# A change to a kernel

A Trainium2 kernel in Tile. Each change is traced through the code before it is run; then its result is given, and at the end why.

## The inputs

From the reference program:

~~~python
D_MODEL = 1024
BATCH = 1
SEQ = 2048
DEPTH = 1
DEC_BATCH = 8
DEC_SEQ = 4
PAST_LEN = 8192
PAGE_SIZE = 128
HEAD_DIM = 64
N_HEADS = 8
N_KV_HEADS = 2
GROUP = N_HEADS // N_KV_HEADS
ATTN_DIM = N_HEADS * HEAD_DIM
KV_DIM = N_KV_HEADS * HEAD_DIM
WINDOW = 128
BLOCK = WINDOW
ROPE_THETA = 500000.0
ROPE_DIM = HEAD_DIM // 4
CONV_DIM = D_MODEL // 2
CONV_WIDTH = 31
FFN_DIM = -(-8 * D_MODEL // (3 * 256)) * 256
RMS_EPS = 1e-6
LN_EPS = 1e-5
NEG_INF = -1e30
IN_SIZES = (ATTN_DIM, KV_DIM, KV_DIM, CONV_DIM, CONV_DIM, D_MODEL, D_MODEL)
IN_COLS = sum(IN_SIZES)
IN_SPLITS = tuple(int(s) for s in np.cumsum(IN_SIZES)[:-1])
kernel_name = "hybrid_conformer_conv_swa_sink_decoder_step"
_first_inputs = setup_inputs
_narrow_inputs = setup_inputs
~~~

The reference program's inputs, by name, type and shape:

~~~text
x_prompt: float32 [1, 2048, 1024]
x_sample: float32 [8, 4, 1024]
state_k_win: float32 [1, 8, 128, 2, 64]
state_v_win: float32 [1, 8, 128, 2, 64]
state_conv: float32 [1, 8, 30, 512]
c_prompt: float32 [1, 1024]
c_sample: float32 [8, 1024]
norm1_g: float32 [1, 1024]
norm2_g: float32 [1, 1024]
w_ada: float32 [1, 1024, 6144]
b_ada: float32 [1, 6144]
w_in: float32 [1, 1024, 3840]
sinks: float32 [1, 8]
w_attn_o: float32 [1, 512, 1024]
conv_w: float32 [1, 31, 512]
conv_b: float32 [1, 512]
conv_ln_g: float32 [1, 512]
conv_ln_b: float32 [1, 512]
w_conv_o: float32 [1, 512, 1024]
w_out: float32 [1, 1024, 1024]
w_ffn_in: float32 [1, 1024, 5632]
w_ffn_out: float32 [1, 2816, 1024]
final_norm_g: float32 [1024]
~~~

## The kernel

This version passes the check below. Parts that the changes do not touch are left out, as marked.

~~~python
from contextlib import ExitStack
import numpy as np
import concourse.bass as bass
import concourse.tile as tile
from concourse import mybir
from concourse._compat import with_exitstack
F32 = mybir.dt.float32
F32R = mybir.dt.float32r
AF = mybir.ActivationFunctionType
ALU = mybir.AluOpType
AX = mybir.AxisListType
D = 1024
T = 2048
NB_S = 8
S_LEN = 4
NS = NB_S * S_LEN
PAST = 8192
HD = 64
WIN = 128
CD = 512
CW = 31
FF = 2816
KD = D // 128
KC = CD // 128
KF = FF // 128
RMS_EPS = 1e-6
LN_EPS = 1e-5
NEG = -1e30
Q0, K0, V0, GA0, GB0, TA0, TC0 = 0, 512, 640, 768, 1280, 1792, 2816
GROUPS = [
# ... lines 31 to 33 left out
SLOT = 1056
VROWS = [("b_ada", 48), ("norm1_g", 8), ("norm2_g", 8), ("conv_b", 4), ("conv_ln_g", 4), ("conv_ln_b", 4)]
def host_constants():
    f = np.float32
    inv = (f(500000.0) ** (-np.arange(0, 16, 2, dtype=f) / f(16))).astype(f)
    pos = np.concatenate([np.arange(T, dtype=f), np.tile(PAST + np.arange(S_LEN, dtype=f), NB_S)]).astype(f)
# ... lines 40 to 66 left out
class Timed:
    def __init__(self, eng, cost):
        self.eng, self.cost, self.t = eng, cost, 0.0
    def __getattr__(self, name):
        f = getattr(self.eng, name)
        def call(*args, **kw):
            self.t += self.cost(name, args, kw)
            return f(*args, **kw)
        return call
def free_size(ap):
    n = 1
    for d in ap.shape[1:]:
        n *= d
    return n
def dve_cost(name, args, kw):
    n = free_size(kw["in_"] if name == "tensor_reduce" else kw["out"] if "out" in kw else args[0])
    if name == "memset":
        return n / 0.96 / 2
    if name == "reciprocal":
        n *= 8
    if name == "scalar_tensor_tensor":
        n += 65
    return (n + 60) / 0.96
def pe_cost(name, args, kw):
    if name == "transpose":
        return 109.0
    rhs = args[2]
    n = free_size(rhs)
    if rhs.dtype == F32:
        return 4 * max(n, 128) / 2.4
    return max(n, 256) / 2.4 + 2.6
class Builder:
    def __init__(self, ctx, tc, a, o):
        self.tc, self.nc, self.a, self.o = tc, tc.nc, a, o
        self.V = Timed(self.nc.vector, dve_cost)
        self.T = Timed(self.nc.tensor, pe_cost)
        P = bass.MemoryType.PSUM
        self.big = ctx.enter_context(tc.tile_pool(name="big", bufs=30))
        self.tmpp = ctx.enter_context(tc.tile_pool(name="tmpp", bufs=11))
        self.wrp = ctx.enter_context(tc.tile_pool(name="wrp", bufs=3))
        self.wpp = ctx.enter_context(tc.tile_pool(name="wpp", bufs=4))
        self.const = ctx.enter_context(tc.tile_pool(name="const", bufs=1))
        self.small = ctx.enter_context(tc.tile_pool(name="small", bufs=2))
        self.pmm = ctx.enter_context(tc.tile_pool(name="pmm", bufs=4, space=P))
        self.pss = ctx.enter_context(tc.tile_pool(name="pss", bufs=2, space=P))
        self.ptt = ctx.enter_context(tc.tile_pool(name="ptt", bufs=2, space=P))
        self.xT_d = [[self.dram(f"xT{g}_{f}", (128, GROUPS[g]["w"])) for f in range(KD)] for g in range(2)]
        self.gate_d = [[self.dram(f"gate{g}_{m}", (128, GROUPS[g]["w"])) for m in range(16)] for g in range(2)]
        self.tasks = []
# ... lines 116 to 118 left out
        self.bg = []
        self.plan = []
        self.raws, self.units = [], []
    def dram(self, name, shape):
        return self.nc.dram_tensor(name, shape, F32, kind="Internal").ap()
    def slot(self, name, w=SLOT, dt=F32):
        return self.big.tile([128, w], dt, tag="s", name=name)
    def tmp(self, name, w=512, dt=F32):
        return self.tmpp.tile([128, w], dt, tag="tmp", name=name)
    def mm(self):
        return self.pmm.tile([128, 512], F32, tag="mm", name="mm")
    def ps(self):
        return self.pss.tile([128, 512], F32, tag="ps", name="ps")
    def pt(self):
        return self.ptt.tile([128, 512], F32, tag="pt", name="pt")
    def add_unit(self, key, fill):
        self.plan.append((key, fill))
    def w_dma(self):
        i = len(self.raws)
        if i < self.n_boot:
            raw = self.slot("wr0", 1024)
        else:
            raw = self.wrp.tile([128, 1024], F32, tag="wr", name="wr")
        self.plan[i][1](raw)
        self.raws.append(raw)
    def w_conv(self):
        i = len(self.units)
        raw = self.raws[i]
        hi = self.wpp.tile([128, 1024], F32R, tag="wh", name="wh")
        lo = self.wpp.tile([128, 1024], F32R, tag="wl", name="wl")
        self.nc.scalar.activation(out=hi, in_=raw, func=AF.Copy)
        eng = self.V if i < self.n_boot else self.nc.gpsimd
        eng.tensor_tensor(out=lo, in0=raw, in1=hi.bitcast(F32), op=ALU.subtract)
        self.raws[i] = None
        self.units.append((hi, lo))
    NBUF = 4
    def w_prefetch(self):
        n = len(self.plan)
        while True:
            if len(self.raws) < min(n, max(self.n_raw, len(self.units) + 3)):
                self.w_dma()
            elif len(self.units) < min(n, self.done + self.NBUF) and len(self.units) < len(self.raws):
                self.w_conv()
            else:
                return
    def w_next(self, key):
        i = self.used
        assert self.plan[i][0] == key, (self.plan[i][0], key)
        self.used += 1
        self.w_prefetch()
        u = self.units[i]
        self.units[i] = None
        return u
    def w_done(self, n=1):
        self.done += n
        self.w_prefetch()
    def build_plan(self):
        nc, a = self.nc, self.a
        def cols(w, c0):
            def fill(raw):
                nc.sync.dma_start(out=raw.rearrange("p (k m) -> p k m", k=8),
                                  in_=w[:, c0:c0 + 128].rearrange("(k p) m -> p k m", p=128))
            return fill
        def qcols(j):
            def fill(raw):
                r = raw.rearrange("p (k m) -> p k m", k=8)
                for s, h in ((0, j), (1, 4 + j)):
                    nc.sync.dma_start(out=r[:, :, s * 64:s * 64 + 64],
                                      in_=a["w_in"][:, h * 64:h * 64 + 64].rearrange("(k p) m -> p k m", p=128))
            return fill
        def half(w, c0):
            def fill(raw):
                nc.sync.dma_start(out=raw.rearrange("p (k m) -> p k m", k=4),
                                  in_=w[:, c0:c0 + 256].rearrange("(k p) m -> p k m", p=128))
            return fill
        def ahalf(c0):
            def fill(raw):
                r = raw.rearrange("p (k m) -> p k m", k=4)
                for s in range(2):
                    nc.sync.dma_start(out=r[s * 64:s * 64 + 64],
                                      in_=a["w_attn_o"][s * 256:s * 256 + 256, c0:c0 + 256].rearrange("(j d) m -> d j m", d=64))
            return fill
        def rows(w, r0):
            def fill(raw):
                nc.sync.dma_start(out=raw, in_=w[r0:r0 + 128, :])
            return fill
        def ada(q, u):
            def fill(raw):
                nc.sync.dma_start(out=raw.rearrange("p (k m) -> p k m", k=2),
                                  in_=a["w_ada"][u * 256:u * 256 + 256, q * 512:q * 512 + 512].rearrange("(k p) m -> p k m", p=128))
            return fill
        w_in, ffi, ffo = a["w_in"], a["w_ffn_in"], a["w_ffn_out"]
        late = [(q, u) for q in range(4, 12) for u in range(4)]
        def add_in(key):
            fills = {"gb": lambda i: cols(w_in, GB0 + i * 128), "ga": lambda i: cols(w_in, GA0 + i * 128),
                     "k": lambda i: cols(w_in, K0), "v": lambda i: cols(w_in, V0), "q": qcols,
                     "gate": lambda i: cols(w_in, TA0 + i * 128)}
            self.add_unit(key, fills[key[0]](key[2]))
        order = self.in_order(0)
        for q in (2, 0):
            for u in range(4):
                self.add_unit(("ada", q, u), ada(q, u))
        for key in order[:2]:
            add_in(key)
        for q in (3, 1):
            for u in range(4):
                self.add_unit(("ada", q, u), ada(q, u))
        for key in order[2:4]:
            add_in(key)
        self.n_boot = len(self.plan)
        for g in range(2):
            for n, key in enumerate(self.in_order(g)):
                if g == 1 or n >= 4:
                    add_in(key)
                if g == 0 and n >= 4:
                    q, u = late.pop(0)
                    self.add_unit(("ada", q, u), ada(q, u))
            for m in range(4):
                self.add_unit(("ao", g, m), ahalf(m * 256))
                while late and g == 0 and (m < 3 or late):
                    q, u = late.pop(0)
                    self.add_unit(("ada", q, u), ada(q, u))
                    if m < 3 and len(late) % 2 == 0:
                        break
            for m in range(4):
                self.add_unit(("co", g, m), half(a["w_conv_o"], m * 256))
            for m in range(8):
                self.add_unit(("wo", g, m), cols(a["w_out"], m * 128))
            for key in self.ffn_order():
                if key[0] == "G1":
                    f = key[1]
                    self.add_unit(("fg", g, f), cols(ffi, f * 128))
                    self.add_unit(("fu", g, f), cols(ffi, FF + f * 128))
                else:
                    for f in (2 * key[1], 2 * key[1] + 1):
                        self.add_unit(("fo", g, f), rows(ffo, f * 128))
        self.used = self.done = self.n_raw = 0
    def in_order(self, g):
        out = []
        for i in (0, 1):
            out += [("gb", g, i), ("ga", g, i)]
        out += [("k", g, 0), ("v", g, 0)] + [("q", g, j) for j in range(4)]
        for i in (2, 3):
            out += [("gb", g, i), ("ga", g, i)]
        return out + [("gate", g, m) for m in range(16)]
    def ffn_order(self):
        out = [("G1", 0), ("G1", 1)]
        for p in range(1, KF // 2):
            out += [("G1", 2 * p), ("G2", p - 1), ("G1", 2 * p + 1)]
        return out + [("G2", KF // 2 - 1)]
    def step(self, gens, i=0):
        try:
            return next(gens[i])
        except StopIteration:
            gens.pop(i)
            return 1
    def pump(self, slack=2500):
        if self.tasks and self.T.t >= self.task_t:
            self.task_t = max(self.task_t, self.T.t - 3000) + self.task_dt
            self.step(self.tasks)
        self.V.t = max(self.V.t, self.T.t - 4000)
        i = 0
        while i < len(self.soon):
            if self.step(self.soon, i) is None:
                i += 1
        i = 0
        while i < len(self.bg) and self.V.t < self.T.t + slack:
            if self.step(self.bg, i) is None:
                i += 1
    def drain(self, tasks=True):
        while (tasks and self.tasks) or self.bg:
            if tasks and self.tasks:
                self.step(self.tasks)
            i = 0
            while i < len(self.bg):
                if self.step(self.bg, i) is None:
                    i += 1
        self.V.t = self.T.t
    def run(self, gen):
        for _ in gen:
            pass
    def gemm(self, ps, cw, terms, hi_first=False):
        n = len(terms)
        mms = []
        for wh, wl, xh, xl in terms:
            mms += [(0, wh, xh), (1, wh, xl), (0, wl, xh)]
        if hi_first:
            mms.sort(key=lambda t: t[0])
        for i, (_, w, x) in enumerate(mms):
            self.T.matmul(ps[:, :cw], w, x, start=(i == 0), stop=(i == 3 * n - 1))
    def gemm_tile(self, unit, act, c0, cw, nk=8, mo=0, hi_first=False):
        wh = unit[0].rearrange("p (k m) -> p k m", k=nk)
        wl = unit[1].rearrange("p (k m) -> p k m", k=nk)
        ps = self.mm()
        s = slice(mo * 128, mo * 128 + 128)
        self.gemm(ps, cw, [(wh[:, k, s], wl[:, k, s], act[k][0][:, c0:c0 + cw], act[k][1][:, c0:c0 + cw]) for k in range(nk)],
                  hi_first)
        return ps
    def gemm_group(self, keys, act, g, evac, hi_first=False, ready=None):
        units = [self.w_next(k) for k in keys]
        evs = [evac(k) for k in keys]
        chunks = GROUPS[g]["chunks"]
        for n, (c0, cw) in enumerate(chunks):
            while ready is not None and ready() < c0 + cw:
                self.step(self.bg)
            for u, ev in zip(units, evs):
                ps = self.gemm_tile(u, act, c0, cw, hi_first=hi_first)
                ev(ps, c0, cw)
                self.pump()
                if n == len(chunks) - 1:
                    self.w_done()
    def sample_cols(self, g, c0, cw):
        if g == 1 and c0 + cw == GROUPS[1]["w"]:
            return cw - NS, True
        return cw, False
    def bview(self, ap):
        return ap.rearrange("p (b t) -> p b t", t=S_LEN)
    def bvec(self, m, f):
        return m[:, f, 1:9].unsqueeze(2).to_broadcast([128, NB_S, S_LEN])
    def params(self):
        nc, a = self.nc, self.a
        c = self.const
        crow = self.slot("crow", 1024)
        nc.sync.dma_start(out=crow[0:1], in_=a["c_prompt"])
        nc.sync.dma_start(out=crow[1:9], in_=a["c_sample"])
        self.ident = c.tile([128, 128], F32, name="ident")
        nc.sync.dma_start(out=self.ident, in_=a["ident"])
        self.ones = c.tile([128, 128], F32, name="ones")
        self.V.memset(self.ones, 1.0)
        self.mean_d = c.tile([128, 1], F32, name="mean_d")
        self.V.memset(self.mean_d, 1.0 / D)
        self.mean_c = c.tile([128, 1], F32, name="mean_c")
        self.V.memset(self.mean_c, 1.0 / CD)
        self.mhalf = c.tile([128, 1], F32, name="mhalf")
        self.V.memset(self.mhalf, -0.5)
        ps = self.pt()
        for k in range(KD):
            self.T.transpose(ps[:, k * 9:k * 9 + 9], crow[:9, k * 128:k * 128 + 128], self.ident[:9, :9])
        cT = c.tile([128, KD, 9], F32, name="cT")
        nc.scalar.activation(out=cT.rearrange("p k b -> p (k b)"), in_=ps[:, :72], func=AF.Silu)
        self.cs2 = c.tile([128, KD, 18], F32R, name="cs2")
        self.V.tensor_copy(self.cs2[:, :, :9], cT)
        self.V.tensor_tensor(out=self.cs2[:, :, 9:], in0=cT, in1=self.cs2[:, :, :9].bitcast(F32), op=ALU.subtract)
        self.mods = {n: c.tile([128, KD, 9], F32, name=f"mod_{n}") for n in self.MODN}
    def params_vec(self):
        nc, a, c = self.nc, self.a, self.const
        rows = self.slot("vrows", 128)
        r0 = 0
        self.vec = c.tile([128, 76], F32, name="vec")
        self.voff = {}
        for name, n in VROWS:
            nc.sync.dma_start(out=rows[r0:r0 + n], in_=a[name].rearrange("o (n p) -> (o n) p", p=128))
            self.voff[name] = r0
            r0 += n
        ps = self.pt()
        self.T.transpose(ps[:, :r0], rows[:r0, :], self.ident[:r0, :r0])
        self.V.tensor_copy(self.vec, ps[:, :r0])
    def params2(self):
        nc, a, c = self.nc, self.a, self.const
        self.cw = c.tile([128, KC, CW], F32, name="cw")
        wr = self.slot("cwr", CD)
        nc.sync.dma_start(out=wr[:CW], in_=a["conv_w"][0])
        ps = self.pt()
        for i in range(KC):
            self.T.transpose(ps[:, i * CW:(i + 1) * CW], wr[:CW, i * 128:i * 128 + 128], self.ident[:CW, :CW])
        self.V.tensor_copy(self.cw.rearrange("p i w -> p (i w)"), ps[:, :KC * CW])
        self.sink = c.tile([128, 8], F32, name="sink")
        nc.sync.dma_start(out=self.sink, in_=a["sinks"][0].partition_broadcast(128))
        self.mask = c.tile([128, 256], F32, name="mask")
        nc.sync.dma_start(out=self.mask, in_=a["mask"][0])
        self.sink_s = c.tile([128, 2], F32, name="sink_s")
        for v in range(2):
            for j in range(4):
                nc.sync.dma_start(out=self.sink_s[j * 32:j * 32 + 32, v:v + 1],
                                  in_=a["sinks"][0, v * 4 + j:v * 4 + j + 1].partition_broadcast(32))
        self.kg = c.tile([128, 128 + SLOT], F32, name="kg")
        nc.gpsimd.memset(self.kg[:, :128], 0.0)
        self.uh = c.tile([128, KC, CW - 1], F32, name="uh")
        nc.gpsimd.memset(self.uh, 0.0)
        self.us = c.tile([128, KC, NS], F32, name="us")
        self.vz = []
        for i in range(3):
            t = c.tile([128, 2, 3, 64], F32R, name=f"vz{i}")
            nc.gpsimd.memset(t.bitcast(F32), 0.0)
            self.vz.append(t)
    def v(self, name, i):
        r = self.voff[name] + i
        return self.vec[:, r:r + 1]
    MODN = ("B1", "A1", "G1", "B2", "A2", "G2")
    def ada_unit(self, q, u):
        nc = self.nc
        w = self.w_next(("ada", q, u))
        wh, wl = (t.rearrange("p (k m) -> p k m", k=2) for t in w)
        if u == 0:
            self.ada_ps = self.mm()
        ps = self.ada_ps
        for k in range(2):
            c = self.cs2[:, 2 * u + k, :]
            self.T.matmul(ps[:18], c, wh[:, k], start=(u == 0 and k == 0), stop=False)
            self.T.matmul(ps[:18], c, wl[:, k], start=False, stop=(u == 3 and k == 1))
        self.w_done()
        if u == 0:
            self.ada_flush()
        if u < 3:
            return
        row = self.tmp("arow")
        self.V.tensor_copy(row[:18], ps[:18])
        def tail():
            pt = self.pt()
            for i in range(4):
                self.T.transpose(pt[:, i * 18:i * 18 + 18], row[:18, i * 128:i * 128 + 128], self.ident[:18, :18])
            n, f0 = self.MODN[q // 2], (q % 2) * 4
            dst = self.mods[n][:, f0:f0 + 4]
            p3 = pt[:, :72].rearrange("p (f b) -> p f b", f=4)
            r = self.voff["b_ada"] + q * 4
            self.V.tensor_tensor(out=dst, in0=p3[:, :, 9:], in1=self.vec[:, r:r + 4].unsqueeze(2).to_broadcast([128, 4, 9]), op=ALU.add)
            self.V.tensor_tensor(out=dst, in0=p3[:, :, :9], in1=dst, op=ALU.add)
            if n[0] == "A":
                r = self.voff["norm%s_g" % n[1]] + f0
                self.V.scalar_tensor_tensor(out=dst, in0=dst, scalar=1.0, in1=self.vec[:, r:r + 4].unsqueeze(2).to_broadcast([128, 4, 9]),
                                            op0=ALU.add, op1=ALU.mult)
        self.ada_tail = tail
    def ada_flush(self):
        if self.ada_tail is not None:
            self.ada_tail()
            self.ada_tail = None
    def ada_next(self):
        while self.used < len(self.plan) and self.plan[self.used][0][0] == "ada":
            self.ada_unit(*self.plan[self.used][0][1:])
    def tok_tiles(self, g, c0, cw):
        out = []
        c = c0
        while c < c0 + cw:
            w = min(128, c0 + cw - c)
            out.append((c, w))
            c += w
        return out
    def x_cols(self, g, c0, w):
        if c0 >= 1024:
            return self.a["x_sample"].rearrange("b t d -> (b t) d")[c0 - 1024:c0 - 1024 + w]
        t0 = GROUPS[g]["t0"] + c0
        return self.a["x_prompt"][0, t0:t0 + w]
    def x_load(self, g, c0, cw):
        out = []
        for c, w in self.tok_tiles(g, c0, cw):
            xt = self.slot("xt", 1024)
            self.nc.sync.dma_start(out=xt[:w], in_=self.x_cols(g, c, w))
            out.append((c, w, xt))
        return out
    def x_block(self, g, c0, cw, tiles, ss, keep):
        nc = self.nc
        for c, w, xt in tiles:
            for e in range(2):
                junk = self.tmp("junk")
                nc.scalar.activation(out=junk[:w], in_=xt[:w, e * 512:e * 512 + 512], func=AF.Square,
                                     accum_out=ss[:w, e, c // 128:c // 128 + 1])
        nf = min(KD, 512 // cw)
        for n, f0 in enumerate(range(0, KD, nf)):
            ps = self.pt()
            for f in range(f0, f0 + nf):
                for c, w, xt in tiles:
                    o = (f - f0) * cw + c - c0
                    self.T.transpose(ps[:, o:o + w], xt[:w, f * 128:f * 128 + 128], self.ident[:w, :w])
            dst = keep[f0] if keep is not None else self.tmp("xst")[:, :nf * cw]
            if n % 2:
                nc.scalar.activation(out=dst, in_=ps[:, :nf * cw], func=AF.Copy)
            else:
                self.V.tensor_copy(dst, ps[:, :nf * cw])
            for f in range(f0, f0 + nf):
                nc.sync.dma_start(out=self.xT_d[g][f][:, c0:c0 + cw], in_=dst[:, (f - f0) * cw:(f - f0 + 1) * cw])
            if n % 2:
                yield None
    def x_rstd(self, ss, t0, n):
        s = ss[:, 0, t0:t0 + n]
        self.V.tensor_tensor(out=s, in0=s, in1=ss[:, 1, t0:t0 + n], op=ALU.add)
        self.V.tensor_scalar(out=s, in0=s, scalar1=1.0 / D, scalar2=RMS_EPS, op0=ALU.mult, op1=ALU.add)
        self.nc.gpsimd.tensor_tensor(out=s, in0=s, in1=self.mhalf.to_broadcast([128, n]), op=ALU.pow)
    def x_second(self):
        ss = self.ss1
        blocks = [(i * 256, 256) for i in range(4)] + [(1024, NS)]
        tiles = self.x_load(1, *blocks[0])
        yield None
        for i, (c0, cw) in enumerate(blocks):
            nxt = self.x_load(1, *blocks[i + 1]) if i + 1 < len(blocks) else None
            yield from self.x_block(1, c0, cw, tiles, ss, None)
            tiles = nxt
        self.x_rstd(ss, 0, 9)
    def diag(self, r, t0, toks):
        dg = self.tmp("dg")
        full = sum(1 for _, w in toks if w == 128)
        if full:
            self.V.tensor_tensor(out=dg.rearrange("p (t q) -> p t q", q=128)[:, :full],
                                 in0=self.ident.unsqueeze(1).to_broadcast([128, full, 128]),
                                 in1=r[:, t0:t0 + full].unsqueeze(2).to_broadcast([128, full, 128]), op=ALU.mult)
        if full < len(toks):
            w = toks[-1][1]
            o = full * 128
            self.V.tensor_scalar(out=dg[:w, o:o + w], in0=self.ident[:w, :w], scalar1=r[:w, t0 + full:t0 + full + 1],
                                 scalar2=None, op0=ALU.mult)
        return dg
    def diag_bcast(self, dg, toks):
        ps = self.ps()
        full = sum(1 for _, w in toks if w == 128)
        if full:
            self.T.matmul(ps[:, :full * 128], self.ones, dg[:, :full * 128], start=True, stop=True)
        if full < len(toks):
            w = toks[-1][1]
            o = full * 128
            self.T.matmul(ps[:, o:o + w], self.ones[:w, :], dg[:w, o:o + w], start=True, stop=True)
        return ps
    def bcast_rows(self, r, t0, toks):
        return self.diag_bcast(self.diag(r, t0, toks), toks)
    def scaled(self, g, x, rb, A, f, c0, cw):
        pw, smp = self.sample_cols(g, c0, cw)
        t = self.tmp("t")
        self.V.scalar_tensor_tensor(out=t[:, :pw], in0=x[:, :pw], scalar=self.mods[A][:, f, 0:1], in1=rb[:, :pw],
                                    op0=ALU.mult, op1=ALU.mult)
        if smp:
            ts = self.bview(t[:, pw:cw])
            self.V.tensor_tensor(out=t[:, pw:cw], in0=x[:, pw:cw], in1=rb[:, pw:cw], op=ALU.mult)
            self.V.tensor_tensor(out=ts, in0=ts, in1=self.bvec(self.mods[A], f), op=ALU.mult)
            self.V.tensor_tensor(out=ts, in0=ts, in1=self.bvec(self.mods["B" + A[1]], f), op=ALU.add)
        return t
    def modulate(self, g, t, B, f, c0, cw, hi, lo):
        nc = self.nc
        pw, smp = self.sample_cols(g, c0, cw)
# ... lines 545 to 548 left out
        def low():
            self.V.scalar_tensor_tensor(out=lo[:, c0:c0 + pw], in0=t[:, :pw], scalar=bias, in1=hi[:, c0:c0 + pw].bitcast(F32),
                                        op0=ALU.add, op1=ALU.subtract)
            if smp:
                self.V.tensor_tensor(out=lo[:, c0 + pw:c0 + cw], in0=t[:, pw:cw], in1=hi[:, c0 + pw:c0 + cw].bitcast(F32),
                                     op=ALU.subtract)
# ... lines 555 to 557 left out
    def flush_low(self):
        if self.low is not None:
            self.low()
            self.low = None
    def h_chunk(self, g, keep, rb, c0, cw, fs=range(KD)):
        for f in fs:
            if self.h[f] is None:
                self.h[f] = (self.slot("hh", dt=F32R), self.slot("hl", dt=F32R))
            xv = keep[f] if keep is not None else self.x_fetch()
            t = self.scaled(g, xv, rb, "A1", f, c0, cw)
            self.modulate(g, t, "B1", f, c0, cw, *self.h[f])
            yield 0
        self.flush_low()
    def x_fetch(self, n=1):
        while self.x_order and len(self.xs) < 3 + n:
            f, c0, cw = self.x_order.pop(0)
            t = self.tmp("xx")
            self.nc.sync.dma_start(out=t[:, :cw], in_=self.xT_d[1][f][:, c0:c0 + cw])
            self.xs.append(t[:, :cw])
        return self.xs.pop(0) if n else None
    def h_second(self):
        rbs = []
        for c0, cw in GROUPS[1]["chunks"]:
# ... lines 581 to 596 left out
        for i, (c0, cw) in enumerate(GROUPS[1]["chunks"]):
# ... lines 598 to 600 left out
    def in_evac(self, key):
        nc = self.nc
        kind, g, i = key
        W = GROUPS[g]["w"]
        if kind == "gb":
            sg = self.sg = self.slot("sg")
            def evac(ps, c0, cw):
                nc.scalar.activation(out=sg[:, c0:c0 + cw], in_=ps[:, :cw], func=AF.Sigmoid)
# ... lines 609 to 612 left out
            def evac(ps, c0, cw):
                pw, smp = self.sample_cols(g, c0, cw)
                self.V.tensor_tensor(out=u[:, CW - 1 + c0:CW - 1 + c0 + pw], in0=ps[:, :pw], in1=sg[:, c0:c0 + pw], op=ALU.mult)
                if smp:
                    self.V.tensor_tensor(out=self.us[:, i], in0=ps[:, pw:cw], in1=sg[:, c0 + pw:c0 + cw], op=ALU.mult)
        elif kind in "kvq":
# ... lines 619 to 634 left out
            def evac(ps, c0, cw):
                nc.scalar.activation(out=dst[:, c0:c0 + cw], in_=ps[:, :cw], func=AF.Copy)
        else:
            def evac(ps, c0, cw):
                st = self.tmp("gst")
                nc.scalar.activation(out=st[:, :cw], in_=ps[:, :cw], func=AF.Copy)
                nc.sync.dma_start(out=self.gate_d[g][i][:, c0:c0 + cw], in_=st[:, :cw])
        return evac
    def in_done(self, key):
        nc = self.nc
        kind, g, i = key
        W = GROUPS[g]["w"]
# ... lines 647 to 659 left out
    def mixer_in(self, g, skip=0):
        order = self.in_order(g)[skip:]
        if g == 1:
            self.boot_state(g)
            self.tasks += self.finals
            self.task_dt = 4000
            self.gemm_group(order[:3], self.h, g, self.in_evac, True, lambda: self.h_ready)
            for key in order[:3]:
                self.in_done(key)
            order = order[3:]
        for key in order:
            if key[0] == "k":
                while self.tasks:
                    self.step(self.tasks)
                self.task_dt = 4700
            self.gemm_group([key], self.h, g, self.in_evac)
            self.in_done(key)
            if key == ("gate", g, 14):
                self.gate_start(g)
            if g == 0:
                self.ada_next()
        self.h = None
    def boot_state(self, g):
        self.q = []
        self.u = [None] * KC
        self.u_ready = [False] * KC
# ... lines 686 to 692 left out
        def rest():
            yield None
            self.V.tensor_tensor(out=x[:80], in0=x[:80], in1=cos[:80, :W], op=ALU.mult)
            yield None
            self.V.tensor_tensor(out=x[:80], in0=x[:80], in1=sw[:80, :W], op=ALU.add)
            if then is not None:
                yield None
                then()
        self.soon.append(rest())
    def hist_raws(self):
        raws = [self.tmp("hraw") for _ in range(2)]
        for r in range(2):
            self.nc.sync.dma_start(out=raws[r][:120], in_=self.a["state_conv"][0, r * 4:r * 4 + 4].rearrange("b t c -> (b t) c"))
        return raws
    def hist_load(self, raws):
        hist = [self.slot(f"hist{i}", 2 * NB_S * 34).rearrange("p (i b t) -> p i b t", i=2, b=NB_S) for i in range(2)]
        def fill():
            for r in range(2):
                ps = self.pt()
                for i in range(KC):
                    self.T.transpose(ps[:, i * 120:i * 120 + 120], raws[r][:120, i * 128:i * 128 + 128], self.ident[:120, :120])
                for i in range(KC):
                    self.V.tensor_copy(hist[i // 2][:, i % 2, r * 4:r * 4 + 4, :CW - 1],
                                       ps[:, i * 120:i * 120 + 120].rearrange("p (b t) -> p b t", t=CW - 1))
                raws[r] = None
                yield None
            for i in range(KC):
                self.V.tensor_copy(hist[i // 2][:, i % 2, :, CW - 1:], self.bview(self.us[:, i]))
        return hist, fill()
    def conv_state_out(self):
        nc, o = self.nc, self.o
        ps = self.pt()
        for i in range(KC):
            self.T.transpose(ps[:NS, i * 128:i * 128 + 128], self.us[:, i], self.ident)
        st = self.tmp("cst")
        nc.scalar.activation(out=st[:NS], in_=ps[:NS], func=AF.Copy)
        for b in range(NB_S):
            nc.sync.dma_start(out=o["conv_sample"][0, b, CW - 1 - S_LEN:], in_=st[b * S_LEN:(b + 1) * S_LEN])
        nc.sync.dma_start(out=o["conv_sample"][0, :, :CW - 1 - S_LEN], in_=self.a["state_conv"][0, :, S_LEN:])
# ... lines 732 to 778 left out
        self.V.tensor_tensor(out=sm[:, :W], in0=dw[0][:, :W], in1=dw[1][:, :W], op=ALU.add)
# ... lines 780 to 784 left out
        for c0, cw in chunks:
# ... lines 786 to 799 left out
        for c0, cw in chunks:
# ... lines 801 to 814 left out
    def rstd_bcast(self, g, sm, c0, cw, ones, eps):
# ... lines 816 to 819 left out
        vs = self.small.tile([128, 4], F32, tag="vs", name="vs")
# ... lines 821 to 834 left out
    def vz_write(self, z, src, w=128):
        nc = self.nc
        src = src.rearrange("p (v d) -> p v d", v=2)
        nc.scalar.activation(out=z[:w, 0, 0:3:2], in_=src, func=AF.Copy)
        self.V.tensor_tensor(out=z[:w, 1, 0:3:2], in0=src, in1=z[:w, 0, 0:3:2].bitcast(F32), op=ALU.subtract)
    def vz_read(self, z, hl, kv, w=128):
        return z[:w, hl, kv:kv + 2].rearrange("p a d -> p (a d)")
    def v_block(self, g, n, i):
        nc = self.nc
        ps = self.pt()
        self.T.transpose(ps[:, :128], self.vT[:, n * 128:n * 128 + 128], self.ident)
        self.vz_write(self.vz[i], ps[:, :128])
        if g == 1 and n == 7:
            st = self.tmp("vst", 128)
            self.V.tensor_copy(st, ps[:, :128])
            nc.sync.dma_start(out=self.o["v_win_prompt"][0, 0].rearrange("t v d -> t (v d)"), in_=st)
    def attn_scores(self, n, kv, mask):
        nc = self.nc
        r = slice(kv * 64, kv * 64 + 64)
        mx = self.small.tile([128, 4], F32, tag="mx", name="mx")
        es = self.small.tile([128, 4], F32, tag="es", name="es")
        den = self.small.tile([128, 4], F32, tag="den", name="den")
        P = []
# ... lines 858 to 869 left out
        self.V.scalar_tensor_tensor(out=mx, in0=mx, scalar=0.125, in1=sink, op0=ALU.mult, op1=ALU.max)
        self.V.tensor_tensor(out=es, in0=sink, in1=mx, op=ALU.subtract)
        self.V.tensor_scalar(out=mx, in0=mx, scalar1=-1.0, scalar2=None, op0=ALU.mult)
# ... lines 873 to 876 left out
    def attn_normalise(self, st):
        nc = self.nc
        P, den, es = st
        self.V.tensor_tensor(out=den, in0=den, in1=es, op=ALU.add)
        self.V.reciprocal(out=den, in_=den)
        for j in range(4):
            nc.gpsimd.tensor_scalar(out=P[j], in0=P[j], scalar1=den[:, j:j + 1], scalar2=0.0, op0=ALU.mult, op1=ALU.add)
    def attn_transpose(self, st):
        nc = self.nc
        out = []
        for s in range(2):
            ps = self.pt()
            for j in range(4):
                self.T.transpose(ps[:, j * 128:j * 128 + 128], st[0][j][:, s * 128:s * 128 + 128], self.ident)
            hi, lo = self.tmp("pth", dt=F32R), self.tmp("ptl", dt=F32R)
            nc.scalar.activation(out=hi, in_=ps, func=AF.Copy)
            self.V.tensor_tensor(out=lo, in0=ps, in1=hi.bitcast(F32), op=ALU.subtract)
            out.append((hi, lo))
        return out
    def attn_pv(self, o, bi, kv, pt):
        nc = self.nc
        for s, (hi, lo) in enumerate(pt):
            z = self.vz[(bi + s) % 3]
            zh, zl = self.vz_read(z, 0, kv), self.vz_read(z, 1, kv)
            self.T.matmul(o, zh, hi, start=(kv == 0 and s == 0), stop=False)
            self.T.matmul(o, zh, lo, start=False, stop=False)
            self.T.matmul(o, zl, hi, start=False, stop=(kv == 1 and s == 1))
    def attn_gen(self, g):
# ... lines 905 to 913 left out
        def pv_first():
            prev["p1"] = self.attn_transpose(prev.pop("s1"))
            prev["o"] = self.mm()
            self.attn_pv(prev["o"], prev["bi"], 0, prev.pop("p0"))
        def pv_second():
            n, o = prev["n"], prev["o"]
            self.attn_pv(o, prev["bi"], 1, prev.pop("p1"))
            for j in range(4):
                nc.scalar.activation(out=self.q[j][:, n * 128:n * 128 + 128], in_=o[:, j * 128:j * 128 + 128], func=AF.Copy)
# ... lines 923 to 953 left out
        W = GROUPS[g]["w"]
# ... lines 955 to 959 left out
    def sample_attn(self):
# ... lines 961 to 978 left out
        for c0, cw in ((0, 512), (512, 512), (1024, NS)):
            masks.append(self.tmp("smask"))
            nc.sync.dma_start(out=masks[-1][:, :cw], in_=a["smask"][:, c0:c0 + cw])
        for name, src in (("k", self.kg[:, 1152:1184]), ("v", self.vT[:, 1024:1056])):
            ps = self.pt()
            self.T.transpose(ps[:NS, :128], src, self.ident)
            st = self.small.tile([NS, 128], F32, tag=name + "new", name=name + "new", bufs=1)
# ... lines 986 to 993 left out
        for kv in range(2):
            r = slice(kv * 64, kv * 64 + 64)
            sc = self.slot("sc")
            mx = self.small.tile([128, 8], F32, tag="smx", name="smx", bufs=1)
# ... lines 998 to 1048 left out
        yield 0
    def split(self, src, W, name, eng=None):
        nc = self.nc
        hi, lo = self.slot(name + "h", dt=F32R), self.slot(name + "l", dt=F32R)
        nc.scalar.activation(out=hi[:, :W], in_=src[:, :W], func=AF.Copy)
        (eng or nc.vector).tensor_tensor(out=lo[:, :W], in0=src[:, :W], in1=hi[:, :W].bitcast(F32), op=ALU.subtract)
        return hi, lo
    def gate_start(self, g):
        self.gate_order = [(m, c0, cw) for m in range(16) for c0, cw in GROUPS[g]["chunks"]]
        self.gates = []
        self.gate_fill(g, 4)
    def gate_fill(self, g, n):
        while self.gate_order and len(self.gates) < n:
            m, c0, cw = self.gate_order.pop(0)
            t = self.tmp("gl")
            self.nc.sync.dma_start(out=t[:, :cw], in_=self.gate_d[g][m][:, c0:c0 + cw])
            self.gates.append([t[:, :cw], False])
    def gate_next(self, g):
        self.gate_fill(g, 5)
        for e in self.gates[:2]:
            if not e[1]:
                self.nc.scalar.activation(out=e[0], in_=e[0], func=AF.Sigmoid)
                e[1] = True
        return self.gates.pop(0)[0]
# ... lines 1073 to 1118 left out
        def xload(m):
            t = self.slot("x2")
            nc.sync.dma_start(out=t[:, :W], in_=self.xT_d[g][m])
            xl.append(t)
# ... lines 1123 to 1130 left out
            def evac(ps, c0, cw):
                self.residual(g, ps, x2, "G1", m, c0, cw)
                s = slice(c0, c0 + cw)
                if m == 0:
                    nc.scalar.activation(out=self.sq[:, s], in_=x2[:, s], func=AF.Square)
                else:
                    q = self.tmp("sqt")
                    nc.scalar.activation(out=q[:, :cw], in_=x2[:, s], func=AF.Square)
                    self.V.tensor_tensor(out=self.sq[:, s], in0=self.sq[:, s], in1=q[:, :cw], op=ALU.add)
                if m == 7 and c0 == 0:
                    self.bg.append(self.norm2(g))
# ... lines 1142 to 1150 left out
    def residual(self, g, ps, x2, Gn, m, c0, cw):
        nc = self.nc
        pw, smp = self.sample_cols(g, c0, cw)
        xs = x2[:, c0:c0 + pw]
        self.V.scalar_tensor_tensor(out=xs, in0=ps[:, :pw], scalar=self.mods[Gn][:, m, 0:1], in1=xs, op0=ALU.mult, op1=ALU.add)
        if smp:
            t = self.small.tile([128, NS], F32, tag="rs", name="rs")
            self.V.tensor_tensor(out=self.bview(t), in0=self.bview(ps[:, pw:cw]), in1=self.bvec(self.mods[Gn], m), op=ALU.mult)
            self.V.tensor_tensor(out=x2[:, c0 + pw:c0 + cw], in0=x2[:, c0 + pw:c0 + cw], in1=t, op=ALU.add)
    def norm2(self, g):
        chunks = GROUPS[g]["chunks"]
        yield None
        for c0, cw in chunks:
# ... lines 1164 to 1184 left out
        self.sq = None
    def ffn_group(self, fs, g, h, act, hi_first=False):
        nc = self.nc
        sgs = {}
# ... lines 1189 to 1192 left out
                def ev(ps, c0, cw):
                    sg = sgs[f][c0] = self.tmp("fsg")
                    nc.scalar.activation(out=sg[:, :cw], in_=ps[:, :cw], func=AF.Silu)
# ... lines 1196 to 1198 left out
                def ev(ps, c0, cw):
                    sg = sgs[f].pop(c0)[:, :cw]
                    self.V.tensor_tensor(out=sg, in0=ps[:, :cw], in1=sg, op=ALU.mult)
                    nc.scalar.activation(out=hi[:, c0:c0 + cw], in_=sg, func=AF.Copy)
                    nc.gpsimd.tensor_tensor(out=lo[:, c0:c0 + cw], in0=sg, in1=hi[:, c0:c0 + cw].bitcast(F32), op=ALU.subtract)
# ... lines 1204 to 1209 left out
    def ffn(self, g, tail):
# ... lines 1211 to 1217 left out
        for step, key in enumerate(order):
# ... lines 1219 to 1225 left out
            else:
# ... lines 1227 to 1235 left out
                for c0, cw in chunks:
# ... lines 1237 to 1243 left out
                    if last:
                        (self.tasks if g == 1 else self.finals).append(self.final(g, c0, cw, self.x2))
                self.w_done(2)
                for f in fs:
                    del act[f]
    def final(self, g, c0, cw, x2):
        nc = self.nc
        for c, w in self.tok_tiles(g, c0, cw):
            pa, pb = self.ps(), self.pt()
            ss = self.small.tile([128, 2], F32, tag="fs", name="fs")
            ys = []
            for i, ps in enumerate((pa, pb)):
                y = self.tmp("y")
                ys.append(y)
                for f in range(4):
                    self.T.transpose(ps[:w, f * 128:f * 128 + 128], x2[i * 4 + f][:, c:c + w], self.ident)
                nc.scalar.activation(out=y[:w], in_=ps[:w], func=AF.Square, accum_out=ss[:w, i:i + 1])
            self.V.tensor_tensor(out=ss[:w, 0:1], in0=ss[:w, 0:1], in1=ss[:w, 1:2], op=ALU.add)
            self.V.tensor_scalar(out=ss[:w, 0:1], in0=ss[:w, 0:1], scalar1=1.0 / D, scalar2=RMS_EPS, op0=ALU.mult, op1=ALU.add)
            nc.gpsimd.tensor_tensor(out=ss[:w, 0:1], in0=ss[:w, 0:1], in1=self.mhalf[:w], op=ALU.pow)
            ysam = self.o["y_sample"].rearrange("b t d -> (b t) d")
            for i, (ps, y) in enumerate(zip((pa, pb), ys)):
                s = slice(i * 512, i * 512 + 512)
                self.V.scalar_tensor_tensor(out=y[:w], in0=ps[:w], scalar=ss[:w, 0:1], in1=self.gf[:w, s], op0=ALU.mult, op1=ALU.mult)
                t0 = GROUPS[g]["t0"] + c
                k = min(w, 1024 - c)
                if k > 0:
                    nc.sync.dma_start(out=self.o["y_prompt"][0, t0:t0 + k, s], in_=y[:k])
                if k < w:
                    k = max(k, 0)
                    nc.sync.dma_start(out=ysam[c + k - 1024:c + w - 1024, s], in_=y[k:w])
            yield 0
    def boot(self):
        nc = self.nc
        (c0, cw), (c1, _) = GROUPS[0]["chunks"]
        x0 = self.x_load(0, c0, cw)
        self.n_raw = 16
        self.w_prefetch()
        def halves():
            pair = [self.slot(f"xT{f}", 1024) for f in range(KD // 2)]
            return [p[:, e:e + 512] for p in pair for e in (0, 512)]
        keep = halves()
        ss0 = self.const.tile([128, 2, 9], F32, name="ss0")
        self.ss1 = self.const.tile([128, 2, 9], F32, name="ss1")
        self.V.memset(self.ss1, 1.0)
        self.run(self.x_block(0, c0, cw, x0, ss0, keep))
        x0 = None
        self.x_rstd(ss0, 0, 4)
        toks = self.tok_tiles(0, c0, cw)
        dg = self.diag(ss0[:, 0], 0, toks)
        self.h = [None] * KD
        order = self.in_order(0)[:4]
        self.boot_state(0)
        for u in range(4):
            self.ada_unit(2, u)
        rb = self.diag_bcast(dg, toks)
        for u in range(4):
            self.ada_unit(0, u)
        self.n_raw = self.n_boot
        wu = [self.w_next(k) for k in order[:2]]
        pss = []
        def part(i, k0):
            if k0 == 0:
                pss.append(self.mm())
            ps = pss[i]
            wh, wl = (t.rearrange("p (k m) -> p k m", k=8) for t in wu[i])
            for k in range(k0, k0 + 4):
                xh, xl = (t[:, c0:c0 + cw] for t in self.h[k])
                self.T.matmul(ps[:, :cw], wh[:, k], xh, start=(k == 0), stop=False)
                self.T.matmul(ps[:, :cw], wh[:, k], xl, start=False, stop=False)
                self.T.matmul(ps[:, :cw], wl[:, k], xh, start=False, stop=(k == 7))
        self.ada_unit(3, 0)
        self.run(self.h_chunk(0, keep, rb, c0, cw, range(4)))
        for u in range(1, 4):
            self.ada_unit(3, u)
        part(0, 0)
        self.ada_unit(1, 0)
        self.ada_unit(1, 1)
        part(1, 0)
        self.ada_unit(1, 2)
        self.ada_unit(1, 3)
        x1 = self.x_load(0, c1, cw)
        self.ada_flush()
        self.run(self.h_chunk(0, keep, rb, c0, cw, range(4, 8)))
        rb = None
        keep = halves()
        self.params2()
        evs = [self.in_evac(k) for k in order]
        for i in range(2):
            part(i, 4)
            evs[i](pss[i], c0, cw)
        wu += [self.w_next(k) for k in order[2:]]
        evs[2](self.gemm_tile(wu[2], self.h, c0, cw), c0, cw)
        self.run(self.x_block(0, c1, cw, x1, ss0, keep))
        self.x_rstd(ss0, 4, 4)
        toks = self.tok_tiles(0, c1, cw)
        dg = self.diag(ss0[:, 0], 4, toks)
        evs[3](self.gemm_tile(wu[3], self.h, c0, cw), c0, cw)
        rb = self.diag_bcast(dg, toks)
        self.run(self.h_chunk(0, keep, rb, c1, cw))
        rb = keep = None
        for i, key in enumerate(order):
            ps = self.gemm_tile(wu[i], self.h, c1, cw, hi_first=(i == 0))
            evs[i](ps, c1, cw)
            self.w_done()
            self.in_done(key)
            self.pump()
        self.bg.insert(0, self.x_second())
    def program(self):
        nc = self.nc
        self.build_plan()
        self.low = self.ada_tail = self.h2 = None
        self.h2_ready = 0
        self.m_free = False
        self.finals = []
        self.params()
        self.params_vec()
        self.boot()
        for g in range(2):
            self.mixer_in(g, 4 if g == 0 else 0)
            self.mixer_out(g)
            self.h2_ready = 0
            self.ffn(g, None)
            self.m_free = False
            if g == 0:
                n = len(self.bg)
                while self.h_ready == 0:
                    self.step(self.bg)
        self.drain()
@with_exitstack
def trunk_kernel(ctx: ExitStack, tc: tile.TileContext, a, o):
    b = Builder(ctx, tc, a, o)
    with tc.manual_schedule():
        b.program()
_INS = ["x_prompt", "x_sample", "state_k_win", "state_v_win", "state_conv", "c_prompt", "c_sample", "norm1_g", "norm2_g",
        "w_ada", "b_ada", "w_in", "sinks", "w_attn_o", "conv_w", "conv_b", "conv_ln_g", "conv_ln_b", "w_conv_o", "w_out",
        "w_ffn_in", "w_ffn_out", "final_norm_g"]
_SQUEEZE = {"w_ada", "w_in", "w_attn_o", "w_conv_o", "w_out", "w_ffn_in", "w_ffn_out"}
_OUTS = [
# ... lines 1383 to 1386 left out
def kernel(**inputs):
    import concourse.bacc as bacc
    from concourse.bass_utils import run_bass_kernel_spmd
    nc = bacc.Bacc("TRN2", target_bir_lowering=False, num_devices=1)
    arrays, a, o = {}, {}, {}
    for name in _INS:
# ... lines 1393 to 1396 left out
        a[name] = nc.dram_tensor(f"in_{name}", x.shape, mybir.dt.from_np(x.dtype), kind="ExternalInput").ap()
    for name, x in host_constants().items():
        arrays[f"const_{name}"] = x
        a[name] = nc.dram_tensor(f"const_{name}", x.shape, F32, kind="ExternalInput").ap()
    for name, shape in _OUTS:
        o[name] = nc.dram_tensor(f"out_{name}", shape, F32, kind="ExternalOutput").ap()
# ... lines 1403 to 1407 left out
~~~

## The check

Each version is built for the chip and then run in the instruction-level simulator with its race detector on. The run must end, and the outputs must be finite and agree with the reference within bounds. A version can fail by a data race, a semaphore race, a deadlock, NaN or inf, wrong values, a read of memory that it has not written, or a refusal by the build. The simulator fills memory that was never written with NaN and refuses most reads of bytes that still belong to an earlier tile. Tile gives a tile its slot at its first write; tiles of one tag take their slots in the order in which the code first writes them, while other ready work may be reordered; a deadlock over slots is found when the kernel is built.

## Change 1, to the kernel above

~~~diff
--- before.py
+++ after.py
@@ -144,20 +144,25 @@
     def w_conv(self):
         i = len(self.units)
         raw = self.raws[i]
-        hi = self.wpp.tile([128, 1024], F32R, tag="wh", name="wh")
-        lo = self.wpp.tile([128, 1024], F32R, tag="wl", name="wl")
+        if i in self.boot_ada:
+            hi, lo = self.slot("bh", 1024, F32R), self.slot("bl", 1024, F32R)
+        else:
+            hi = self.wpp.tile([128, 1024], F32R, tag="wh", name="wh")
+            lo = self.wpp.tile([128, 1024], F32R, tag="wl", name="wl")
         self.nc.scalar.activation(out=hi, in_=raw, func=AF.Copy)
-        eng = self.V if i < self.n_boot else self.nc.gpsimd
+        eng = self.V if i < self.n_boot and i % 3 else self.nc.gpsimd
         eng.tensor_tensor(out=lo, in0=raw, in1=hi.bitcast(F32), op=ALU.subtract)
         self.raws[i] = None
         self.units.append((hi, lo))
     NBUF = 4
-    def w_prefetch(self):
+    def w_prefetch(self, conv=True):
         n = len(self.plan)
         while True:
-            if len(self.raws) < min(n, max(self.n_raw, len(self.units) + 3)):
+            nu = len(self.units)
+            ahead = 8 if nu < self.n_boot - 8 else 6 if nu < self.n_boot else 3
+            if len(self.raws) < min(n, nu + ahead):
                 self.w_dma()
-            elif len(self.units) < min(n, self.done + self.NBUF) and len(self.units) < len(self.raws):
+            elif conv and nu < min(n, self.done + (5 if nu < self.n_boot - 2 else self.NBUF)) and nu < len(self.raws):
                 self.w_conv()
             else:
                 return
@@ -226,6 +231,7 @@
         for key in order[2:4]:
             add_in(key)
         self.n_boot = len(self.plan)
+        self.boot_ada = {i for i, (key, _) in enumerate(self.plan) if key[0] == "ada"}
         for g in range(2):
             for n, key in enumerate(self.in_order(g)):
                 if g == 1 or n >= 4:
@@ -252,7 +258,7 @@
                 else:
                     for f in (2 * key[1], 2 * key[1] + 1):
                         self.add_unit(("fo", g, f), rows(ffo, f * 128))
-        self.used = self.done = self.n_raw = 0
+        self.used = self.done = 0
     def in_order(self, g):
         out = []
         for i in (0, 1):
@@ -335,14 +341,16 @@
         return ap.rearrange("p (b t) -> p b t", t=S_LEN)
     def bvec(self, m, f):
         return m[:, f, 1:9].unsqueeze(2).to_broadcast([128, NB_S, S_LEN])
-    def params(self):
+    def params_load(self):
         nc, a = self.nc, self.a
-        c = self.const
-        crow = self.slot("crow", 1024)
+        crow = self.crow = self.slot("crow", 1024)
         nc.sync.dma_start(out=crow[0:1], in_=a["c_prompt"])
         nc.sync.dma_start(out=crow[1:9], in_=a["c_sample"])
-        self.ident = c.tile([128, 128], F32, name="ident")
+        self.ident = self.const.tile([128, 128], F32, name="ident")
         nc.sync.dma_start(out=self.ident, in_=a["ident"])
+    def params(self):
+        nc, c, crow = self.nc, self.const, self.crow
+        self.crow = None
         self.ones = c.tile([128, 128], F32, name="ones")
         self.V.memset(self.ones, 1.0)
         self.mean_d = c.tile([128, 1], F32, name="mean_d")
@@ -467,11 +475,6 @@
         return out
     def x_block(self, g, c0, cw, tiles, ss, keep):
         nc = self.nc
-        for c, w, xt in tiles:
-            for e in range(2):
-                junk = self.tmp("junk")
-                nc.scalar.activation(out=junk[:w], in_=xt[:w, e * 512:e * 512 + 512], func=AF.Square,
-                                     accum_out=ss[:w, e, c // 128:c // 128 + 1])
         nf = min(KD, 512 // cw)
         for n, f0 in enumerate(range(0, KD, nf)):
             ps = self.pt()
@@ -484,10 +487,19 @@
                 nc.scalar.activation(out=dst, in_=ps[:, :nf * cw], func=AF.Copy)
             else:
                 self.V.tensor_copy(dst, ps[:, :nf * cw])
-            for f in range(f0, f0 + nf):
-                nc.sync.dma_start(out=self.xT_d[g][f][:, c0:c0 + cw], in_=dst[:, (f - f0) * cw:(f - f0 + 1) * cw])
-            if n % 2:
-                yield None
+            if keep is None:
+                for f in range(f0, f0 + nf):
+                    nc.sync.dma_start(out=self.xT_d[g][f][:, c0:c0 + cw], in_=dst[:, (f - f0) * cw:(f - f0 + 1) * cw])
+                if n % 2:
+                    yield None
+        for c, w, xt in tiles:
+            for e in range(2):
+                junk = self.tmp("junk")
+                nc.scalar.activation(out=junk[:w], in_=xt[:w, e * 512:e * 512 + 512], func=AF.Square,
+                                     accum_out=ss[:w, e, c // 128:c // 128 + 1])
+    def x_spill(self, g, c0, cw, keep):
+        for f in range(KD):
+            self.nc.sync.dma_start(out=self.xT_d[g][f][:, c0:c0 + cw], in_=keep[f])
     def x_rstd(self, ss, t0, n):
         s = ss[:, 0, t0:t0 + n]
         self.V.tensor_tensor(out=s, in0=s, in1=ss[:, 1, t0:t0 + n], op=ALU.add)
@@ -1276,9 +1288,11 @@
     def boot(self):
         nc = self.nc
         (c0, cw), (c1, _) = GROUPS[0]["chunks"]
+        self.params_load()
         x0 = self.x_load(0, c0, cw)
-        self.n_raw = 16
-        self.w_prefetch()
+        self.params()
+        self.params_vec()
+        self.w_prefetch(conv=False)
         def halves():
             pair = [self.slot(f"xT{f}", 1024) for f in range(KD // 2)]
             return [p[:, e:e + 512] for p in pair for e in (0, 512)]
@@ -1299,7 +1313,6 @@
         rb = self.diag_bcast(dg, toks)
         for u in range(4):
             self.ada_unit(0, u)
-        self.n_raw = self.n_boot
         wu = [self.w_next(k) for k in order[:2]]
         pss = []
         def part(i, k0):
@@ -1325,6 +1338,7 @@
         x1 = self.x_load(0, c1, cw)
         self.ada_flush()
         self.run(self.h_chunk(0, keep, rb, c0, cw, range(4, 8)))
+        self.x_spill(0, c0, cw, keep)
         rb = None
         keep = halves()
         self.params2()
@@ -1341,6 +1355,7 @@
         evs[3](self.gemm_tile(wu[3], self.h, c0, cw), c0, cw)
         rb = self.diag_bcast(dg, toks)
         self.run(self.h_chunk(0, keep, rb, c1, cw))
+        self.x_spill(0, c1, cw, keep)
         rb = keep = None
         for i, key in enumerate(order):
             ps = self.gemm_tile(wu[i], self.h, c1, cw, hi_first=(i == 0))
@@ -1356,8 +1371,6 @@
         self.h2_ready = 0
         self.m_free = False
         self.finals = []
-        self.params()
-        self.params_vec()
         self.boot()
         for g in range(2):
             self.mixer_in(g, 4 if g == 0 else 0)
~~~

### Trace

1. Hunks in order.
- `w_conv`: the boot ada units take `bh`/`bl` from `big` (tag `s`, 30 slots) instead of `wpp`, and every third boot unit subtracts on gpsimd.
- `w_prefetch`: gains a `conv` flag, a lookahead of 8, 6 or 3 raws past `nu`, and a conversion window of 5 or 4 past `done`.
- `build_plan`: adds `boot_ada` and drops `n_raw`.
- `params`: splits off `params_load`, which holds `crow` and `ident`.
- `x_block`: squares move after the transposes, and the store to `xT_d` happens only when `keep is None`. `x_spill` is new.
- `boot`: calls the params first, then prefetch without conversion, and spills after each `h_chunk`.
- `program`: drops the two params calls.

2. Numbers. `n_boot` is 8 ada + 2 + 8 ada + 2 = 20. Plan indices 0-7 and 10-17 are ada; 8, 9, 18 and 19 are `order[:4]`. `boot_ada` is computed right after `n_boot`, so it holds the 16 ada indices, and it exists before `boot` calls `w_prefetch`. No printed line still reads `n_raw`.

3. Are the moved names written before they are read? `params_load` writes `self.crow` and `self.ident`; `params` reads `crow` rows 0-8, which its two DMAs fill, and `params_vec` follows. `x_block` transposes use `ident`, loaded earlier. `cs2`, `mods`, `vec` and `mhalf` are all made before the first `ada_unit` and `x_rstd`. The move is closed by `self.params()` standing before `self.w_prefetch(conv=False)`.

4. Do the squares still precede their reader? `self.run(self.x_block(...))` exhausts the generator, and `x_rstd(ss0, 0, 4)` follows it. Columns 0-3 of both halves are written by `accum_out`. In `x_second` the squares of block i come after its last yield, but `yield from` ends before `x_rstd(ss, 0, 9)`. The order holds. `x_block` with `keep` now reaches no yield, yet it remains a generator, so `run` still drives it.

5. Spills. `keep` is 8 views of 4 slots. `x_spill` stores `keep[f]` after `h_chunk`, which on the printed lines only reads `xv`; the `modulate` lines are partly left out. The stores to `xT_d[0]` come before the `xload` reads in `mixer_out`. The first spill precedes `keep = halves()`.

6. Is the new gpsimd subtract legal? `raw`, `hi` and `lo` are all SBUF, so the Trainium skill's ban on GpSimd touching PSUM is not met. Later units already use gpsimd with the same operand form, on whole tiles.

7. Does tag `s` fit 30 slots, counting tiles that still have a later access? Before the first ada: 8 raws + 4 `keep` = 12. In the first `w_next`, five conversions add 10, with raws refilled to 8: 22. After `done` = 9: ada units 11-13 take 6, raws 14-19 take 6, `keep` takes 4, and `h[0..3]` adds 8: 24. Near the second half: `h` 16, `x1` 4, `keep` 4, and then `cwr`, `sg` and `u` tiles bring it to 29 at most on the printed lines, since the boot raws and `bh`/`bl` are gone by then. This tag holds.

8. Tag `wh`/`wl`, 4 buffers: boot units 8, 9, 18 and 19 fill them exactly. Unit 20 needs `nu` = 20 < `done + 4`, so `done` is at least 17. That is met only at the first `w_done` of the last boot loop, after the final `gemm_tile` on `wu[0]`. It fits. Units 18 and 19 exist in time: `done` = 15 permits 18 and `done` = 16 permits 19.

9. Tag `wr` has `bufs=3`, and raws with `i >= n_boot` use it. How many can be outstanding? Walk `w_prefetch`:
- `nu` = 0: `ahead` 8, raws 0-7.
- `nu` = 11: `ahead` 8, raws up to index 18.
- `nu` = 14: `ahead` 6, raws up to 19.
- `done` = 12, after ada (3,3): conversion runs while `nu < 17`, giving `nu` = 17, and raws up to 22. That is 20, 21 and 22 in `wr`: three slots, full.
- `done` = 13, after `ada_unit(1, 0)`: 17 < 18, so unit 17 converts and `nu` = 18. `ahead` is still 6 because 18 < 20, so 23 < 24 and raw 23 is emitted, a fourth `wr` tile.
- `done` = 16, after `ada_unit(1, 3)`: unit 18 converts, `nu` = 19, 24 < 25 emits raw 24, then unit 19 converts and `nu` = 20.

10. Did the old bound allow this? It was `max(self.n_raw, len(self.units) + 3)`: with `n_raw` 20 and at most 20 units it stopped at 23 raws, indices 20-22. It matched `bufs=3` exactly. The new bound breaks that match while `nu` is 18 or 19.

11. What frees a slot for raw 23? Raw 20's last readers are the two instructions of `w_conv` for unit 20, an ACT copy and a gpsimd subtract. By step 8 these are issued only when `done` = 17, inside the final boot loop.

12. Does that loop need work queued behind raw 23? Raw 23's DMA is on `nc.sync`. After it, `x1 = self.x_load(0, c1, cw)` also issues on `nc.sync`, as do `x_spill` and the `params2` loads. The ACT and TensorE streams reach unit 20 only through `x_block(0, c1, cw, x1, ...)`: the transposes read `x1`, ACT copies and squares follow, then `h_chunk` makes the operand of the loop's first `gemm_tile`. The `w_conv` copy sits behind those on ACT.

13. So the cycle is: raw 23's DMA waits for raw 20's slot; the slot waits for unit 20's ACT copy; that copy waits in ACT's queue for the `x1` block; the `x1` DMAs wait behind raw 23 on the sync queue. Can reordering break it? On sync, at least the `x1` loads would have to be lifted over raw 23. The program runs inside `tc.manual_schedule()`, whose body is not printed; its name, and a hand-written interleaver (`pump`, `Timed`), point to code order being kept. Within that order nothing opens the cycle.

14. Weighing. Initialisation, spills, tag `s` and tag `wh` all close. The fault met first is the fourth `wr` tile, certain by count at `done` = 13 if code order is kept. The forecast is a deadlock over the slots of `wr`, reported while the kernel is built. The remaining doubt is whether the builder may move the `x1` loads ahead of the blocked weight DMA.

Verdict before the run: it deadlocks (chance of passing: 20 in 100).

### Result

The version deadlocked.

~~~text
DeadlockException: Deadlock detected!
Tile wr_446 (needed by I-447, InstDMACopy from kernel.py::212) is waiting for a slot of tag 'wr' (without tag= or offset=, a tile's tag is its name) of pool 'wrp' (bufs=3); all of that tag's slots are held by wr_400, wr_410, wr_420.
If the tiles on a line above must be live at the same time, raise bufs= for their tag or give some of them another tag.
  line 1416, in kernel: with tile.TileContext(nc) as tc:
~~~

## Trying a fix

Step 9 found this fault: `wr_446` is raw 23, requested while `nu` is 18, and `wr_400`, `wr_410` and `wr_420` are raws 20, 21 and 22, which fill `bufs=3`. The lookahead needs a cap of three raws past the boot units.

~~~diff
--- before.py
+++ after.py
@@ -161,5 +161,5 @@
             nu = len(self.units)
             ahead = 8 if nu < self.n_boot - 8 else 6 if nu < self.n_boot else 3
-            if len(self.raws) < min(n, nu + ahead):
+            if len(self.raws) < min(n, nu + ahead, max(nu, self.n_boot) + 3):
                 self.w_dma()
             elif conv and nu < min(n, self.done + (5 if nu < self.n_boot - 2 else self.NBUF)) and nu < len(self.raws):
~~~

With `nu` at most 20 the cap is 23 raws, so only 20, 21 and 22 occupy `wr`; beyond that it is `nu + 3`. Raw 23 then follows unit 20's conversion. Early boot lookahead is unchanged, and raws 18 and 19 still arrive in time. Tag `s` stays within 30 by count, about 29 on the printed lines. The remaining risk is a hidden fault in left-out lines. Chance of passing: 85 in 100.

The patched version passed the check.

The pass confirms that holding the count at 23 raws until `nu` exceeds 20 clears the deadlock. It cures the fault and adds no wait beyond the slot count. It gives up only the early requests for raws 23 and 24; the other hunks keep their form, passed together and were not tested alone. The figure of about 29 for tag `s` was counted, not measured. The patched version was not run on a chip.

## Why change 1 failed

The deciding rule is from the check's text, together with the code order that `tc.manual_schedule()` keeps on each engine: Tile gives a tile its slot at its first write, and tiles of one tag are first written in code order. A slot that only later code frees can therefore close a cycle when that code depends on work queued behind the waiting tile. The sync-queue leg is likely, from code order. Before the change, `max(self.n_raw, len(self.units) + 3)` protected these lines.

On a chip. The build stops while the instructions are being ordered, so no program exists and nothing reaches a chip.

The trace in hindsight. The forecast held, by the cause that steps 9 to 13 counted; the deciding ones are 9 and 11.

Step 9 is false where it says "`done` = 16, after `ada_unit(1, 3)`: unit 18 converts"; unit 18 converts at `done` = 15, after `ada_unit(1, 2)`, since 18 < 15 + 4, and raw 24 is asked for there. Step 8 had this right, and the finding at `done` = 13 is untouched. Step 1 is also false in "spills after each `h_chunk`": of the three calls in `boot`, the first, over `range(4)`, has no spill after it.

Step 13 inferred kept order from the name `manual_schedule`; the result shows that no reordering rescued the build. Step 7's total rests partly on left-out lines for `u`; the patched version's pass agrees with its conclusion that the tag fits.

To carry over. When a prefetch bound is rewritten, count the raws outstanding in each pool at every value of the counter, above all where the lookahead crosses from one pool's tiles into another's, and check what is queued behind the tile that has to wait.
